# A change to a kernel

A Trainium2 kernel in Tile. Each change is traced through the code before it is run; then its result is given, and at the end why.

## The inputs

From the reference program:

~~~python
D_MODEL = 1024
BATCH = 1
SEQ = 256
DEPTH = 2
CTX_LEN = 256
GRID_W = 64
N_EVEN = (DEPTH + 1) // 2
N_ODD = DEPTH // 2
RMS_EPS = 1e-6
ADA_STD = 0.5 * D_MODEL ** -0.5
A_HEADS = 4
A_DK = 128
A_DV = 128
A_CHUNK = 64
A_WIDTH = A_HEADS * A_DV
B_GROUPS = 4
B_CH = 128
B_CHUNK = 128
B_WIDTH = B_GROUPS * B_CH
MIX_WIDTH = A_WIDTH + B_WIDTH
EVEN_IN = 3 * A_HEADS * A_DK + 2 * A_WIDTH + 2 * B_WIDTH
C_HEADS = 8
C_NOPE = 128
C_ROPE = 64
C_V = 128
C_QRANK = 384
C_KVRANK = 256
C_IN = C_QRANK + C_KVRANK + C_ROPE
Q_BLOCK = 128
ROPE_THETA = 10000.0
ATTN_SCALE = (C_NOPE + C_ROPE) ** -0.5
M_GROUPS = 4
M_PER_GROUP = 8
M_EXPERTS = M_GROUPS * M_PER_GROUP
M_TOPK = 2
M_FF = 512
M_ROWS = 256
kernel_name = 'hybrid_hgrn2_gmlp_mla_hmoe_dit'
_drawn_inputs = setup_inputs
def setup_inputs(seed: int = 0) -> dict:
    key = jax.random.key(seed)
    ks = iter(jax.random.split(key, 32))
    nrm = lambda shape, s: jax.random.normal(next(ks), shape, jnp.float32) * s
    gain = lambda shape: 1.0 + nrm(shape, 0.01)
    D = D_MODEL
    return {
        'x': nrm((BATCH, SEQ, D), 1.0),
        'c': nrm((BATCH, D), 1.0),
        'ctx': nrm((BATCH, CTX_LEN, D), 1.0),
        'c_ctx': nrm((D,), 1.0),
        'ada_w': nrm((DEPTH, D, 6 * D), ADA_STD),
        'ada_b': nrm((DEPTH, 6 * D), 0.01),
        'norm_mix_g': gain((DEPTH, D)),
        'norm_ffn_g': gain((DEPTH, D)),
        'ev_w_in': nrm((N_EVEN, D, EVEN_IN), D ** -0.5),
        'ev_lb_logits': nrm((N_EVEN + 1, A_HEADS * A_DK), 0.1),
        'ev_onorm_g': gain((N_EVEN, A_DV)),
        'ev_sgu_g': gain((N_EVEN, B_WIDTH)),
        'ev_w_s': nrm((N_EVEN, B_GROUPS, B_CHUNK, B_CHUNK), B_CHUNK ** -0.5),
        'ev_b_s': 1.0 + nrm((N_EVEN, B_GROUPS, B_CHUNK), 0.01),
        'ev_w_out': nrm((N_EVEN, MIX_WIDTH, D), MIX_WIDTH ** -0.5),
        'od_w_in': nrm((N_ODD, D, C_IN), D ** -0.5),
        'od_q_norm_g': gain((N_ODD, C_QRANK)),
        'od_w_uq': nrm((N_ODD, C_QRANK, C_HEADS * (C_NOPE + C_ROPE)), C_QRANK ** -0.5),
        'od_kv_norm_g': gain((N_ODD, C_KVRANK)),
        'od_w_ukv': nrm((N_ODD, C_KVRANK, C_HEADS * (C_NOPE + C_V)), C_KVRANK ** -0.5),
        'od_w_out': nrm((N_ODD, C_HEADS * C_V, D), (C_HEADS * C_V) ** -0.5),
        'moe_w_r1': nrm((DEPTH, D, M_GROUPS), D ** -0.5),
        'moe_b_r1': nrm((DEPTH, M_GROUPS), 0.01),
        'moe_w_r2': nrm((DEPTH, M_GROUPS, D, M_PER_GROUP), D ** -0.5),
        'moe_b_r2': nrm((DEPTH, M_GROUPS, M_PER_GROUP), 0.01),
        'moe_w_gu': nrm((DEPTH, M_EXPERTS, D, 2 * M_FF), D ** -0.5),
        'moe_w_dn': nrm((DEPTH, M_EXPERTS, M_FF, D), M_FF ** -0.5),
        'final_g': gain((D,)),
    }
def setup_inputs(seed=0):
    import zlib
    import numpy as np
    out = dict(_drawn_inputs(seed))
    spreads = {}
    factors = {'ctx': 2.858,
     'ada_b': 3.233,
     'norm_mix_g': 6.736,
     'norm_ffn_g': 5.628,
     'ev_lb_logits': 3.142,
     'ev_onorm_g': 8.0,
     'ev_sgu_g': 8.0,
     'ev_b_s': 8.0,
     'od_q_norm_g': 22.312,
     'od_kv_norm_g': 37.821,
     'moe_b_r1': 7.78,
     'moe_b_r2': 8.0,
     'final_g': 38.539}
    for name, (base, spread) in spreads.items():
        noise = np.random.default_rng([zlib.crc32(name.encode()), seed]).standard_normal(out[name].shape)
        drawn = base * np.exp(spread * noise) if base else spread * noise
        out[name] = __import__('jax').numpy.asarray(drawn.astype(out[name].dtype))
    for name, factor in factors.items():
        out[name] = (out[name] * factor).astype(out[name].dtype)
    return out
~~~

## The kernel

This version passes the check below. Parts that the changes do not touch are left out, as marked.

~~~python
from contextlib import ExitStack
import concourse.bass as bass
import concourse.tile as tile
from concourse import mybir
F32 = mybir.dt.float32
BF = mybir.dt.bfloat16
F32R = mybir.dt.float32r
I32 = mybir.dt.int32
AF = mybir.ActivationFunctionType
OP = mybir.AluOpType
AX = mybir.AxisListType
PSUM = bass.MemoryType.PSUM
DRAM = bass.MemoryType.DRAM
D = 1024
EPS = 1e-6
KC = 8
# ... lines 17 to 20 left out
def body(ctx, tc, I, out, dbg=None, stop=None):
    nc = tc.nc
    dbg = dbg or {}
    def open_wxa(l, n):
        wst = ExitStack()
        return wst, [wst.enter_context(tc.tile_pool(name=f"wxa{l}", bufs=n, side="right", reuse_waits="tile"))] * n
    consts = ctx.enter_context(tc.tile_pool(name="consts", bufs=1))
    wpa = ctx.enter_context(tc.tile_pool(name="wpa", bufs=2))
    wpb = ctx.enter_context(tc.tile_pool(name="wpb", bufs=2))
    dram = ctx.enter_context(tc.tile_pool(name="dram", bufs=1, space=DRAM))
    sm = ctx.enter_context(tc.tile_pool(name="sm", bufs=2))
    mm = nc.tensor.matmul
    tp = nc.tensor.transpose
    act = nc.scalar.activation
    V = nc.vector
# ... lines 36 to 39 left out
    xcp = ctx.enter_context(tc.tile_pool(name="xcp", bufs=1, reuse_waits="tile"))
    xx, xctx = consts.tile([128, 2, D], F32, name="xx"), xcp.tile([128, 2, D], F32, name="w")
    xs = [xx[:, 0], xx[:, 1], xctx[:, 0], xctx[:, 1]]
    for t in range(4):
        src = I["x"][0] if t < 2 else I["ctx"][0]
        nc.sync.dma_start(xs[t], src[(t % 2) * 128:(t % 2 + 1) * 128, :])
    iota = consts.tile([128, 128], F32, name="iota")
    nc.gpsimd.iota(iota, pattern=[[1, 128]], base=1, channel_multiplier=0, allow_small_or_imprecise_dtypes=True)
    ident = consts.tile([128, 128], F32, name="ident")
    nc.gpsimd.iota(ident, pattern=[[1, 128]], base=0, channel_multiplier=-1, allow_small_or_imprecise_dtypes=True)
    before = consts.tile([128, 128], BF, name="before")
    V.tensor_scalar(before, ident, 0.0, None, op0=OP.is_gt)
    V.tensor_scalar(ident, ident, 0.0, None, op0=OP.is_equal)
    ones = consts.tile([128, 128], BF, name="ones")
    V.memset(ones, 1.0)
    class Ps:
        def __init__(self, st, name, nacc, nbt, nad=0, ngu=0, ndn=0):
            self.pool = st.enter_context(tc.tile_pool(name=name, bufs=1, space=PSUM, reuse_waits="tile"))
            self.n = {"mm": nacc, "bt": nbt, "ad": nad, "gu": ngu, "dn": ndn}
# ... lines 59 to 65 left out
    def rsqrt(ss, n, inv, base=None):
# ... lines 67 to 69 left out
        if base is None:
# ... lines 71 to 75 left out
        V.tensor_tensor(a, y, y, op=OP.mult)
        V.tensor_tensor(a, a, v, op=OP.mult)
        V.tensor_scalar(a, a, -0.5, 1.5, op0=OP.mult, op1=OP.add)
        V.tensor_tensor(y, y, a, op=OP.mult)
# ... lines 80 to 82 left out
    def rstd_of(t, width, inv, junk=None):
        ss = sm.tile([128, 1], F32, name="ss", bufs=4)
        act(junk_of(width) if junk is None else junk, t, AF.Square, accum_out=ss)
        return rsqrt(ss, 1, inv)
    def split(src, H, L, eng=None):
        act(H, src, AF.Copy)
        (eng or V).tensor_tensor(L, src, H, op=OP.subtract)
    def mm3(out, lh, ll, rh, rl, start, stop):
        mm(out, lh, rh, start=start, stop=False, skip_group_check=True)
        mm(out, lh, rl, start=False, stop=False, skip_group_check=True)
        return mm(out, ll, rh, start=False, stop=stop, skip_group_check=True)
    def bcast_row(pool, src, n, name, eng=nc.scalar, **kw):
        t = pool.tile([128, n], F32, name=name, **kw)
        eng.dma_start(t, bass.AP(tensor=src.tensor, offset=src.offset, ap=[[0, 128], [1, n]]))
        return t
    def spread(dst, rows, Q, tag):
        for c in range(2):
            p = Q(tag, (128, 4, 128))
            for j in range(4):
                mm(p[:, j, :], ident[0:8, 4 * c + j, None].to_broadcast([8, 128]), rows, start=True, stop=True)
            act(dst[:, 512 * c:512 * c + 512], p.rearrange("p j n -> p (j n)"), AF.Copy)
    class Router:
        def __init__(self, l, NT, rs, cp, Q, eng=nc.gpsimd):
            self.l, self.NT, self.Q = l, NT, Q
            self.hs = [None] * NT
            self.mod = None
# ... lines 109 to 112 left out
            eng.dma_start(wr[:, :, 0:4], I["moe_w_r1"][l].rearrange("(p k) g -> p k g", k=KC))
            for g in range(4):
                eng.dma_start(wr[:, :, 8 * g + 8:8 * g + 16], I["moe_w_r2"][l, g].rearrange("(p k) e -> p k e", k=KC))
            b1, b2 = I["moe_b_r1"][l], I["moe_b_r2"][l]
            eng.dma_start(br[:, 0:4], bass.AP(tensor=b1.tensor, offset=b1.offset, ap=[[0, 128], [1, 4]]))
            eng.dma_start(br[:, 8:40], bass.AP(tensor=b2.tensor, offset=b2.offset, ap=[[0, 128], [1, 32]]))
# ... lines 119 to 131 left out
        def fold(self, cp):
            C, l = self.NT // 2, self.l
            col = cp.tile([128, C, 2, KC], F32, name="rcol")
            for c in range(C):
                nc.scalar.dma_start(col[:, c], mod[l, 3:5, c].rearrange("g (p k) -> p g k", k=KC))
# ... lines 137 to 139 left out
            for c in range(C):
# ... lines 141 to 143 left out
                V.tensor_tensor(wA, self.wr, col[:, c, 0, :, None].to_broadcast([128, KC, 40]), op=OP.mult)
                V.tensor_reduce(s1, wA.rearrange("p k e -> p e k"), axis=AX.X, op=OP.add)
                p = self.Q("bt")
                mm(p[:, 0:40], one, s1, start=True, stop=True)
                V.tensor_tensor(bS, p[:, 0:40], self.br, op=OP.add)
                V.tensor_tensor(wA, self.wr, col[:, c, 1, :, None].to_broadcast([128, KC, 40]), op=OP.mult)
                self.wA.append(wA)
                self.bS.append(bS)
        def half(self, t):
            ss = sm.tile([128, 1], F32, name="ss", bufs=4)
            act(junk_of(512), xs[t][:, 0:512], AF.Square, accum_out=ss)
            V.tensor_scalar(self.v0[:, t:t + 1], ss, 1.0 / D, EPS, op0=OP.mult, op1=OP.add)
        def tile(self, t):
            cp, Q, c = self.cp, self.Q, t // 2
            ss = sm.tile([128, 1], F32, name="ss", bufs=4)
            act(junk_of(512), xs[t][:, 512:1024], AF.Square, accum_out=ss)
            rstd = rsqrt(ss, 1, 1.0 / D, self.v0[:, t:t + 1])
            xT = self.hp.tile([128, KC, 128], F32, name=self.hn, bufs=2)
            xv = xs[t].rearrange("t (p k) -> t k p", k=KC)
            for kk in range(2):
                p = Q("bt", (128, 4, 128))
                for k in range(4):
                    tp(p[:, k, :], xv[:, kk * 4 + k, :], ident)
                act(xT[:, kk * 4:kk * 4 + 4, :], p, AF.Copy)
            pl = Q("bt")
            for k in range(KC):
                mm(pl[:, 0:40], xT[:, k, :], self.wA[c][:, k, :], start=k == 0, stop=k == KC - 1)
            V.scalar_tensor_tensor(self.lg[:, t, :], pl[:, 0:40], rstd, self.bS[c], op0=OP.mult, op1=OP.add)
            return rstd
        def rows(self, t, rstd, hs, A=None, S=None):
            self.hs[t] = hs
            if A is None:
# ... lines 176 to 179 left out
                h2 = self.hp.tile([128, D], F32, name=self.hn, bufs=2)
# ... lines 181 to 183 left out
            h2 = self.cp.tile([128, D], F32, name="h2", bufs=2)
# ... lines 185 to 189 left out
        def route(self, t0, t1):
# ... lines 191 to 194 left out
            def first_hot(x, m, name):
# ... lines 196 to 198 left out
                V.tensor_tensor(qf, x, m[:, :, None].to_broadcast(e), op=OP.is_equal)
                V.scalar_tensor_tensor(qf, qf, -16.0, self.io8[:, None, :].to_broadcast(e), op0=OP.mult, op1=OP.add)
                mn = small([5], name + "m").rearrange("p t g -> p (t g)")
                V.tensor_reduce(mn, qf, axis=AX.X, op=OP.min)
                V.tensor_tensor(qf, qf, mn[:, :, None].to_broadcast(e), op=OP.is_equal)
# ... lines 204 to 214 left out
            def chosen(dst, h):
                for i in range(NT):
                    V.tensor_tensor(dst[:, i].rearrange("p (g e) -> p g e", g=4), h[:, i, 1:5, :],
                                    h1[:, i, 0, 0:4, None].to_broadcast([128, 4, 8]), op=OP.mult)
            chosen(Mb[:, ts], hb)
            prk = Q("bt", (128, 4, 32))
            for i in range(NT):
                t = t0 + i
                mm(prk[:, i, :], before, Mb[:, t, :], start=i == 0, stop=t == 0, skip_group_check=True)
                for u in range(t):
                    mm(prk[:, i, :], ones, Mb[:, u, :], start=False, stop=u == t - 1, skip_group_check=True)
# ... lines 226 to 228 left out
            V.tensor_tensor(ge, lg[:, :, 0:4], m1[:, :, 0:1].to_broadcast([128, NT, 4]), op=OP.subtract)
# ... lines 230 to 240 left out
            V.tensor_tensor(w1, w1, gs.to_broadcast([128, NT, 5]), op=OP.mult)
            V.tensor_tensor(w2, w1, w2, op=OP.mult)
            for h, w in ((hb, w1), (h2, w2)):
                src = h1 if h is hb else h2
                V.tensor_tensor(h.rearrange("p t g e -> p (t g) e"), src.rearrange("p t g e -> p (t g) e"),
                                w.rearrange("p t g -> p (t g)")[:, :, None].to_broadcast([128, NT * 5, 8]), op=OP.mult)
            V.tensor_tensor(fl(hw), fl(hb), fl(h2), op=OP.add)
            chosen(self.wsel[:, ts], hw)
        def blocks(self, cp, Q):
            pc = Q("bt")
            for u in range(self.NT):
                mm(pc[:, 0:32], ones, self.Mb[:, u, :], start=u == 0, stop=u == self.NT - 1)
            nbm = cp.tile([128, 256], F32, name="hh", bufs=2).rearrange("p (e i) -> p e i", i=8)
            V.tensor_copy(nbm, pc[:, 0:32, None].to_broadcast([128, 32, 8]))
            V.tensor_tensor(nbm, nbm, self.thr[:, None, :].to_broadcast([128, 32, 8]), op=OP.is_gt)
# ... lines 256 to 259 left out
    mark = {}
    def load(src, pool, eng=nc.sync):
        r = []
        for i in range(src.shape[0] // 512):
            w = pool.tile([128, 4, src.shape[1]], F32, name="w")
            mark["load"] = eng.dma_start(w, src[i * 512:(i + 1) * 512, :].rearrange("(k p) n -> p k n", p=128))
            r.append(w)
        return r
    mod = dram.tile([2, 6, 2, D], F32, name="mod")
    def even_layer(HL, main):
        pst = ExitStack()
        P = Ps(pst, "ps0", 4, 3, 1)
        W_in, W_out = I["ev_w_in"][0], I["ev_w_out"][0]
        rs = main.enter_context(tc.tile_pool(name="rs0", bufs=1, reuse_waits="tile"))
        ast = ExitStack()
        ap = ast.enter_context(tc.tile_pool(name="ada", bufs=1))
        with ExitStack() as st:
            ep = st.enter_context(tc.tile_pool(name="early", bufs=1))
            mp = st.enter_context(tc.tile_pool(name="mix0", bufs=1))
            rst = ExitStack()
            rp = rst.enter_context(tc.tile_pool(name="raw", bufs=5, side="right", reuse_waits="tile"))
            crow = rp.tile([40, 128], F32, name="crow", bufs=1)
            for i, (src, n) in enumerate(((I["c"][0], 8), (I["c_ctx"], 8), (I["norm_mix_g"][0], 8), (I["ada_b"][0, 0:2 * D], 16))):
                nc.scalar.dma_start(crow[8 * i:8 * i + n, :], src.rearrange("(k p) -> k p", p=128))
            cst = ap.tile([128, KC, 32], F32, name="cst")
            V.memset(cst, 0.0)
            pc = P("bt")
            tp(pc[:, 0:40], crow, ident[0:40, 0:40])
            ce = ep.tile([128, 40], F32, name="ce")
            act(ce[:, 0:16], pc[:, 0:16], AF.Exp, scale=-1.0)
            sigmoid_of(ce[:, 0:16])
            V.tensor_tensor(cst[:, :, 0:2], pc[:, 0:16].rearrange("p (c k) -> p k c", c=2),
                            ce[:, 0:16].rearrange("p (c k) -> p k c", c=2), op=OP.mult)
            V.tensor_copy(ce[:, 16:40], pc[:, 16:40])
            gmix, bcol = ce[:, 16:24], ce[:, 24:40]
            sbi = ap.tile([24, 24, 2], F32, name="sbi")
            nc.gpsimd.iota(sbi, pattern=[[1, 24], [0, 2]], base=0, channel_multiplier=-1,
                           allow_small_or_imprecise_dtypes=True)
            V.tensor_scalar(sbi, sbi, 0.0, None, op0=OP.is_equal)
            blk = ep.tile([128, 128], F32, name="blk")
            V.memset(blk, 0.0)
            V.memset(blk[0:64, 0:64], 1.0)
            V.memset(blk[64:128, 64:128], 1.0)
            jp = ep.tile([128, 128], F32, name="jp")
            nc.gpsimd.iota(jp, pattern=[[1, 128]], base=0, channel_multiplier=-1, allow_small_or_imprecise_dtypes=True)
            tri = {}
            for nm, op in (("inc0", OP.is_ge), ("inc1", OP.is_le), ("sfx0", OP.is_lt), ("sfx1", OP.is_gt)):
                tri[nm] = ep.tile([128, 128], F32R if nm[0] == "s" else F32, name=nm)
# ... lines 308 to 352 stand in the diff
            dg = rp.tile([128, 4, 128], F32, name="diag", bufs=1)
# ... lines 354 to 360 stand in the diff
                       start=True, stop=True)
                if k % 2:
                    act(raw[k], p, AF.Copy)
# ... lines 364 to 381 stand in the diff
                                    op0=OP.mult, op1=OP.add)
                    split(raw[k][:, cs_], hH[c][:, k, :], hL[c][:, k, :])
            def tok(a, k, t):
                return a[t // 2][:, k, (t % 2) * 128:(t % 2 + 1) * 128]
            def load_head(h, pool):
                r = []
                for i in range(2):
                    w = pool.tile([128, 4, 4, 128], F32, name="w")
                    for part in range(4):
                        nc.sync.dma_start(w[:, :, part, :],
                                          W_in[i * 512:(i + 1) * 512, part * 512 + h * 128:part * 512 + (h + 1) * 128]
# ... lines 393 to 409 stand in the diff
            def proj(aH, aL, nxt, pre=None):
                w = ahead.pop(0)
                acc = [P("mm") for _ in range(4)]
                for k in range(KC):
                    if pre is not None:
                        pre(k)
                    WH = mp.tile([128, 512], F32R, name="WH", bufs=4)
                    WL = mp.tile([128, 512], F32R, name="WL", bufs=4)
                    split(w[k // 4][:, k % 4, :], WH, WL)
                    for t in range(4):
                        mm3(acc[t], tok(aH, k, t), tok(aL, k, t), WH, WL, k == 0, k == KC - 1)
                    between(k, nxt, pre is not None)
                return acc
            def evac(t, dst, p):
                act(dst, p, AF.Copy) if t % 2 else V.tensor_copy(dst, p)
            ada_ahead()
            acc = proj(hH, hL, lambda: load_head(0, wpa), modulated)
            rst.close()
            gst = ExitStack()
            gp = gst.enter_context(tc.tile_pool(name="gla", bufs=1, side="right", reuse_waits="tile"))
            lb = gp.tile([128, 512], F32, name="lb")
            olb = gp.tile([128, 512], F32, name="olb")
            with tc.issue_after(mark["load"].ins):
                ong = bcast_row(mp, I["ev_onorm_g"][0], 128, "ong", eng=nc.sync)
                l0 = bcast_row(gp, I["ev_lb_logits"][0], 512, "qT", bufs=2, eng=nc.sync)
                l1 = bcast_row(gp, I["ev_lb_logits"][1], 512, "qT", bufs=2, eng=nc.sync)
                sgug = bcast_row(mp, I["ev_sgu_g"][0], 512, "sgug", eng=nc.sync)
                bsr = mp.tile([4, 128], F32, name="bsr")
                nc.sync.dma_start(bsr, I["ev_b_s"][0])
                wsr = gp.tile([128, 4, 128], F32, name="q")
                nc.sync.dma_start(wsr, I["ev_w_s"][0].rearrange("g t s -> t g s"))
                R = Router(0, 4, rs, ap, P, nc.sync)
            sg = mp.tile([128, 4, 512], F32, name="sg")
            for t in range(4):
                evac(t, sg[:, t, :], acc[t])
            for t in range(4):
# ... lines 446 to 450 left out
                nc.gpsimd.tensor_tensor(sv_, sv_, ong[:, None, :].to_broadcast([128, 4, 128]), op=OP.mult)
            pws = P("bt")
            for g in range(4):
                tp(pws[:, g * 128:(g + 1) * 128], wsr[:, g, :], ident)
            wsT = mp.tile([128, 4, 128], F32, name="wsT")
            V.tensor_copy(wsT.rearrange("p g t -> p (g t)"), pws)
            pbs = P("bt")
            tp(pbs[:, 0:4], bsr, ident[0:4, 0:4])
# ... lines 459 to 471 left out
            def head_proj(h, nxt):
                w = ahead.pop(0)
                acc = [P("mm") for _ in range(4)]
                for k in range(KC):
                    WH = mp.tile([128, 512], F32R, name="WH", bufs=4)
                    WL = mp.tile([128, 512], F32R, name="WL", bufs=4)
# ... lines 478 to 488 left out
                pq = P("bt")
                for t in range(4):
                    tp(pq[:, t * 128:(t + 1) * 128], q[:, t, :], ident)
                qT = gp.tile([128, 512], F32, name="qT", bufs=2)
                act(qT, pq, AF.Copy)
                H[h] = (qT, f, v)
            catO = mp.tile([128, 4, 512], F32, name="catO")
            def gla(h):
                qT, f, v = H.pop(h)
# ... lines 498 to 501 left out
                V.tensor_tensor(f8, f8, olb[:, None, hs].to_broadcast([128, 8, 128]), op=OP.mult)
                V.tensor_tensor(f8, f8, lb[:, None, hs].to_broadcast([128, 8, 128]), op=OP.add)
                lf = gp.tile([128, 4, 2, 128], F32, name="lf")
                act(lf.rearrange("p t d n -> p (t d n)"), ff, AF.Ln)
                kk = f
                V.tensor_scalar(ff, ff, -1.0, 1.0, op0=OP.mult, op1=OP.add)
                qd, kd, kt, S, dec = {}, {}, {}, {}, {}
                for d in range(2):
                    pb = P("bt")
# ... lines 511 to 521 left out
                    pk = P("bt")
                    for t in range(4):
                        tp(pk[:, t * 128:(t + 1) * 128], kk[:, t, d, :], ident)
                    V.tensor_tensor(kd[d], kd[d], pk, op=OP.mult)
                    px = P("bt", (128, 4, 128))
                    lH = gp.tile([128, 4, 128], F32R, name="lH")
                    lL = gp.tile([128, 4, 128], F32R, name="lL")
                    act(lH, lf[:, :, d, :], AF.Copy)
# ... lines 530 to 534 left out
                    nc.gpsimd.tensor_tensor(kt[d], kt[d], kk[:, :, d, :], op=OP.mult)
                for d in range(2):
                    psc = P("bt", (128, 4, 128))
# ... lines 538 to 540 left out
                    V.copy_predicated(am[d], tri[f"inc{d}"].bitcast(I32)[:, None, :].to_broadcast([128, 4, 128]), psc)
# ... lines 542 to 545 left out
                for d in range(2):
                    S[d] = gp.tile([128, 7, 128], F32, name=f"S{d}")
                    pd = [P("bt", (128, 4, 128)) for _ in range(2)]
                    for i in range(7):
                        t, hf = order[d][i]
                        sl = slice(64 * hf, 64 * hf + 64)
                        mm(pd[hf][:, i // 2, :], kt[d][sl, t, :], v[sl, t, :], start=True, stop=True)
                    for i in range(7):
                        t, hf = order[d][i]
                        if i == 0:
                            V.tensor_copy(S[d][:, 0, :], pd[hf][:, 0, :])
                        else:
                            V.scalar_tensor_tensor(S[d][:, i, :], S[d][:, i - 1, :], dec[d][:, t * 2 + hf:t * 2 + hf + 1],
                                                   pd[hf][:, i // 2, :], op0=OP.mult, op1=OP.add)
                po = P("bt", (128, 4, 128))
                for t in range(4):
                    mm(po[:, t, :], as_[:, t, :], v[:, t, :], start=t == 0, stop=False, skip_group_check=True)
                for i in range(1, 8):
                    for d in range(2):
                        t, hf = order[d][i]
                        mm(po[64 * hf:64 * hf + 64, t, :], qd[d][:, t * 128 + 64 * hf:t * 128 + 64 * hf + 64],
                           S[d][:, i - 1, :], start=False, stop=i == 7, skip_group_check=True)
# ... lines 568 to 572 left out
                V.tensor_tensor(o2, po, rstd[:, :, None].to_broadcast([128, 4, 128]), op=OP.mult)
                V.tensor_tensor(o2, o2, sg[:, :, hs], op=OP.mult)
                pt = P("bt")
                for t in range(4):
                    tp(pt[:, t * 128:(t + 1) * 128], o2[:, t, :], ident)
                act(catO[:, h, :], pt, AF.Copy)
# ... lines 579 to 595 left out
            head_proj(0, lambda: load_head(1, wpa))
# ... lines 597 to 600 left out
            for h in range(1, 4):
                gla(h - 1)
                head_proj(h, (lambda: load(W_in[:, 3072:3584], wpa)) if h == 3 else (lambda: load_head(h + 1, wpa)))
# ... lines 604 to 607 left out
            acc = proj(hH, hL, lambda: load(W_in[:, 2560:3072], wpa))
# ... lines 609 to 611 left out
            for t in range(4):
# ... lines 613 to 621 left out
                pv = P("bt", (128, 4, 128))
                for g in range(4):
                    mm(pv[:, g, :], wsT[:, g, :], gv[:, g * 128:(g + 1) * 128], start=True, stop=True)
                V.tensor_tensor(sv[:, t].rearrange("p (g c) -> p g c", g=4), pv,
                                bsc[:, :, None].to_broadcast([128, 4, 128]), op=OP.add)
            acc = proj(hH, hL, lambda: load(W_out[:, 0:512], wpa))
# ... lines 628 to 630 left out
            ahead.append(load(W_out[:, 512:1024], wxa[-1]))
            cH += [HL.tile([128, KC, 256], F32R, name=f"hH{c}") for c in range(2)]
            cL += [HL.tile([128, KC, 256], F32R, name=f"hL{c}") for c in range(2)]
            for t in range(4):
# ... lines 635 to 637 left out
                pt = P("bt", (128, 4, 128))
                for g in range(4):
                    tp(pt[:, g, :], gu[:, g * 128:(g + 1) * 128], ident)
                evac(t, sv[:, t].rearrange("p (g c) -> p g c", g=4), pt)
            w = ahead.pop(0)
            acc0 = [P("mm") for _ in range(4)]
            for k in range(KC):
                cat_split(k)
                WH = mp.tile([128, 512], F32R, name="WH", bufs=4)
                WL = mp.tile([128, 512], F32R, name="WL", bufs=4)
                split(w[k // 4][:, k % 4, :], WH, WL)
                for t in range(4):
                    mm3(acc0[t], tok(cH, k, t), tok(cL, k, t), WH, WL, k == 0, k == KC - 1)
                if k in (1, 4) and adaq:
                    ada_next()
        with ExitStack() as st:
            cp = st.enter_context(tc.tile_pool(name="out0", bufs=1, reuse_waits="tile"))
            R.cp = R.hp = cp
            R.hn = "h2T"
            def residual(t, half, p):
                hs = slice(half * 512, (half + 1) * 512)
                if t % 2 == 0:
                    g_ = mod[0, 2, t // 2]
                    gates[half] = cp.tile([128, 512], F32, name="gate", bufs=2)
                    nc.scalar.dma_start(gates[half], bass.AP(tensor=g_.tensor, offset=g_.offset + half * 512,
                                                            ap=[[0, 128], [1, 512]]))
                y = cp.tile([128, 512], F32, name="ymix", bufs=2)
                V.tensor_tensor(y, p, gates[half], op=OP.mult)
                (V if half else nc.gpsimd).tensor_tensor(xs[t][:, hs], xs[t][:, hs], y, op=OP.add)
            gates = {}
            R.fold(cp)
            ada_ahead(wpa)
            for t in range(4):
                residual(t, 0, acc0[t])
            rows, w, WH, WL = {}, ahead[0], [], []
            for t in range(4):
                c = t // 2
                if t % 2 == 0:
                    rows[c] = (bcast_row(cp, mod[0, 4, c], D, "rA"), bcast_row(cp, mod[0, 3, c], D, "rS"))
                acc = P("mm")
                for k in range(KC):
                    if t == 0:
                        WH.append(cp.tile([128, 512], F32R, name=f"WH{k}"))
                        WL.append(cp.tile([128, 512], F32R, name=f"WL{k}"))
                        split(w[k // 4][:, k % 4, :], WH[k], WL[k])
                    mm3(acc, tok(cH, k, t), tok(cL, k, t), WH[k], WL[k], k == 0, k == KC - 1)
# ... lines 684 to 691 stand in the diff
                ada_next()
        ast.close()
        pst.close()
        return wst, wxa, R
    def moe(R, wxa, nwb, out=None):
        l, NT, cm, wsel, nb, nx, hs = R.l, R.NT, R.cm, R.wsel, R.nb, R.nx, R.hs
        with ExitStack() as st:
            mo = st.enter_context(tc.tile_pool(name=f"moe{l}", bufs=1, reuse_waits="tile"))
            Q = Ps(st, f"psm{l}", 0, 1, 3, 2, 2)
            gate = [bcast_row(mo, mod[l, 5, c], D, f"gt{c}", eng=nc.gpsimd) for c in range(NT // 2)]
            if out is not None:
                fgr = mo.tile([8, 128], F32, name="fgr")
                nc.gpsimd.dma_start(fgr, I["final_g"].rearrange("(k p) -> k p", p=128))
            wxb = st.enter_context(tc.tile_pool(name=f"wxb{l}", bufs=nwb, reuse_waits="tile"))
            n_load = 6 * NE
            if l == 0:
                turn = [wpb] * 2 + [wpa] * 2 + wxa + [wxb] * nwb
                turn = [turn[(i - n_load) % len(turn)] for i in range(len(turn))]
            else:
                turn = [wpb] * 2 + [wpa] * 2 + wxa + [xcp] + [wxb] * nwb
            loads = []
            def load_to(n):
                for i in range(len(loads), min(n, n_load)):
                    p, j = divmod(i, 12)
                    e, j, src = (2 * p + j // 4, j % 4, I["moe_w_gu"]) if j < 8 else (2 * p + (j - 8) // 2, j % 2, I["moe_w_dn"])
                    w = turn[i % len(turn)].tile([128, 2, D], F32, name="w")
                    if i >= n_load - 4:
                        c = (i - n_load + 4) // 2
                        v = w.rearrange("p k (h n) -> p (k h) n", h=2)
                        for e in range(2):
                            nc.sync.dma_start(v[:, 2 * e:2 * e + 2],
                                              src[l, NE - 2 + e, j * 256:(j + 1) * 256, c * 512:(c + 1) * 512]
                                              .rearrange("(k p) n -> p k n", p=128))
                        loads.append(v)
                        continue
                    nc.sync.dma_start(w, src[l, e, j * 256:(j + 1) * 256, :].rearrange("(k p) n -> p k n", p=128))
                    loads.append(w)
            def onehots(places, io, name="P", bufs=1):
                a, n = places.shape[2], io.shape[1]
                P = mo.tile([128, NT, a * n], F32R, name=name, bufs=bufs)
                V.tensor_tensor(P.rearrange("p t (a n) -> p t a n", a=a),
                                io[:, None, None, :].to_broadcast([128, NT, a, n]),
                                places[:, :, :, None].to_broadcast([128, NT, a, n]), op=OP.is_equal)
                return P
            def weigh(P, b, weights):
# ... lines 737 to 739 left out
                V.tensor_tensor(Pw.rearrange("p t (a n) -> p t a n", a=a),
                                P[:, :, 128 * b:128 * b + 128].bitcast(F32).rearrange("p t (a n) -> p t a n", a=a),
                                weights[:, :, :, None].to_broadcast([128, NT, a, n]), op=OP.mult)
                return Pw
            def gather(P, xT, q0=0, q1=4):
                n = P.shape[2]
                m = 512 // n
                for cb in range(2 * q0 // m, 2 * q1 // m):
                    px = Q("ad", (128, m, n))
                    for j in range(m):
                        k = cb * m + j
                        for i in range(2 * NT):
                            t, part = divmod(i, 2)
                            mm(px[:, j, :], hs[t][:, part, 128 * k:128 * k + 128], P[:, t, :],
                               start=i == 0, stop=i == 2 * NT - 1)
                    if R.mod is None:
                        if cb % 2:
                            act(xT[:, cb * m:cb * m + m], px, AF.Copy)
# ... lines 758 to 760 left out
                    for j in range(m):
                        k = cb * m + j
                        S, A = [R.mod[:, g, k:k + 1] for g in range(2)]
# ... lines 764 to 767 left out
            def back(Pw):
                pt = Q("bt", (128, 4, 128))
                for t in range(NT):
                    tp(pt[:, t, :], Pw[:, t, :], ident)
                ws = mo.tile([128, 1], F32, name="ws", bufs=2)
                act(junk_of(NT * 128), pt[:, 0:NT, :].rearrange("p t n -> p (t n)"), AF.Copy, accum_out=ws)
                PT = mo.tile([128, NT, 128], F32R, name="PT", bufs=2)
                V.tensor_scalar(PT, pt[:, 0:NT, :], 0.0, None, op0=OP.is_gt)
                return PT, ws
# ... lines 777 to 795 left out
            def turned(h):
                ph = Q("bt", (128, 2, 2, 2, CAP))
                for par in range(2):
                    for j in range(2):
                        tp(ph[:, par, j].rearrange("p c s -> p (c s)"), h[par][:, j * 128:(j + 1) * 128], ident)
                r = []
                for par in range(2):
                    hT = mo.tile([128, 2, 2, CAP], F32, name="hT", bufs=2)
                    act(hT.rearrange("p c j s -> p j c s"), ph[:, par], AF.Copy)
                    r.append(hT)
# ... lines 806 to 817 left out
            def finish(hT, w, PT, ws, fg):
                py = [Q("dn") for _ in range(2)]
                z = [[Q(n) for n in ("gu", "ad")] for _ in range(2)]
                o_ = mo.tile([128, 2, D], F32, name="xT", bufs=1)
# ... lines 822 to 824 left out
                for c in range(2):
                    cs_ = slice(c * 512, (c + 1) * 512)
                    for t in range(2):
                        mm(z[t][c], ident, xs[t][:, cs_], start=True, stop=False, skip_group_check=c == 0)
# ... lines 829 to 832 left out
                    y.append(yy[:, c])
                    V.scalar_tensor_tensor(y[c], py[c], ws, gate[0][:, cs_], op0=OP.mult, op1=OP.mult)
# ... lines 835 to 837 left out
                for c in range(2):
                    cs_ = slice(c * 512, (c + 1) * 512)
                    for t in range(2):
                        if c:
                            mm(z[t][c], PT[:, t, :].bitcast(F32), y[c], start=False, stop=True)
                        else:
                            for part in range(2):
                                mm(z[t][c], PT[:, t, :], y0[:, part], start=False, stop=part == 1, skip_group_check=True)
                    for t in range(2):
# ... lines 847 to 849 left out
                        if c == 0:
                            V.tensor_scalar(v0[:, t:t + 1], ss, 1.0 / D, EPS, op0=OP.mult, op1=OP.add)
                            continue
                        rstd = rsqrt(ss, 1, 1.0 / D, v0[:, t:t + 1])
                        V.tensor_scalar(o[t], o[t], rstd, None, op0=OP.mult)
                        (nc.sync, nc.scalar)[t].dma_start(out[0, t * 128:(t + 1) * 128, :], o[t])
            def settle(hT, w, PT, ws):
                py = [Q("dn") for _ in range(2)]
                ysx = mo.tile([128, 2, 2, 512], F32, name="xT", bufs=1)
                for c in range(2):
# ... lines 860 to 865 left out
                    for i in range(2):
                        y = ys[:, i]
                        V.scalar_tensor_tensor(y, py[c], ws, gate[i][:, cs_], op0=OP.mult, op1=OP.mult)
# ... lines 869 to 876 left out
                        for t in (2 * i, 2 * i + 1):
                            cb = Q("ad")
# ... lines 879 to 881 left out
            def down(hT, wd, ws):
# ... lines 883 to 891 left out
                for c in range(2):
                    act(y[c][:, 0], py[c], AF.Identity, scale=ws)
                    V.scalar_tensor_tensor(y[c][:, 1], py[c], ws, y[c][:, 0], op0=OP.mult, op1=OP.subtract)
                return y
            def combine(pend, n0=0, n1=2 * NT):
                for n in range(n0, n1 if pend else n0):
                    c, t = divmod(n, NT)
                    cb = Q("ad")
# ... lines 900 to 906 left out
            def overflow(n):
# ... lines 908 to 920 left out
                with tc.For_i(0, n, 1):
# ... lines 922 to 938 left out
                    for src, dst in ((cm, cme), (wsel, we)):
                        V.tensor_tensor(tmp, src, oh[:, None, :].to_broadcast([128, NT, 32]), op=OP.mult)
# ... lines 941 to 943 left out
                    def chunk(src, j):
                        w = wpa.tile([128, 2, D], F32, name="w")
                        nc.sync.dma_start(w, src[l][bass.ds(eb, 1), j * 256:(j + 1) * 256, :]
                                          .rearrange("e (k p) n -> p (e k) n", p=128))
                        return w
                    P = onehots(cme, iota, "y0", 2)
                    xT = mo.tile([128, 8, 128], F32, name="y1", bufs=2)
                    gather(P, xT)
                    PT, ws = back(weigh(P, 0, we))
                    h = gate_up_both(xT, lambda j: chunk(I["moe_w_gu"], j))
                    hT = turned(h)
                    y = down(hT, lambda j: [chunk(I["moe_w_dn"], j)] * 2, ws)
# ... lines 956 to 963 left out
            def step(p):
# ... lines 965 to 971 left out
                if more:
                    P = one_hots((p + 1) // 2)
# ... lines 974 to 986 left out
                PT, ws = back(Pw)
                if p < last:
                    pend.append((down(hT, lambda j: (w[8 + j], w[10 + j]), ws), PT))
                elif out is None:
                    settle(hT, w[8:], PT, ws)
                else:
                    finish(hT, w[8:], PT, ws, fg)
            P = one_hots(0)
# ... lines 995 to 1003 left out
            while turn[i % len(turn)] is not wpa:
# ... lines 1005 to 1009 left out
            with tc.manual_schedule(engines=pes):
                for p in range(MID[l] + 1, NP):
                    if p == last and out is not None:
                        fg = mo.tile([128, D], F32, name="y1", bufs=2)
                        spread(fg, fgr, Q, "bt")
                    step(p)
    def odd_layer(HL, main):
        rs = main.enter_context(tc.tile_pool(name="rs1", bufs=1, reuse_waits="tile"))
        with ExitStack() as st:
            lp = st.enter_context(tc.tile_pool(name="mla", bufs=1, reuse_waits="tile"))
            Q = Ps(st, "psa", 4, 4)
            R = Router(1, 2, rs, lp, Q)
            W_in = I["od_w_in"][0]
            wa, wb = load(W_in[:, 0:384], wpa), load(W_in[:, 384:704], wpb)
            cs = lp.tile([128, 2, 2, 128], F32, name="cs")
            nc.gpsimd.dma_start(cs, I["rope"].rearrange("(t p) a n -> p t a n", p=128))
            rows = lp.tile([53, 128], F32, name="mrow")
            nc.gpsimd.dma_start(rows[48:51, :], I["od_q_norm_g"][0].rearrange("(k p) -> k p", p=128))
            nc.gpsimd.dma_start(rows[51:53, :], I["od_kv_norm_g"][0].rearrange("(k p) -> k p", p=128))
            nc.gpsimd.dma_start(rows[0:32, :], mod[1, 0:2].rearrange("g c (k p) -> (g c k) p", p=128))
            for g in range(2):
                nc.gpsimd.dma_start(rows[32 + 8 * g:40 + 8 * g, :], mod[1, 3 + g, 0].rearrange("(k p) -> k p", p=128))
            pm = Q("bt")
            tp(pm[:, 0:53], rows, ident[0:53, 0:53])
            gcol = lp.tile([128, 5], F32, name="gcol")
            V.tensor_copy(gcol, pm[:, 48:53])
            cols = lp.tile([128, 2, 2, KC], F32, name="mcol")
            V.tensor_copy(cols.rearrange("p g c k -> p (g c k)"), pm[:, 0:32])
            R.mod = rs.tile([128, 2, KC], F32, name="rmod")
            V.tensor_copy(R.mod.rearrange("p g k -> p (g k)"), pm[:, 32:48])
# ... lines 1040 to 1053 left out
            with tc.tile_pool(name="inp", bufs=2, reuse_waits="tile") as ip:
# ... lines 1055 to 1117 left out
            with tc.tile_pool(name="att", bufs=1, reuse_waits="tile") as at:
# ... lines 1119 to 1129 left out
                for g in range(4):
# ... lines 1131 to 1158 left out
                    for h in range(2):
# ... lines 1160 to 1173 left out
                        for t in range(2):
# ... lines 1175 to 1182 left out
                            P = at.tile([128, 4, 128], F32, name="P", bufs=2)
# ... lines 1184 to 1197 left out
            with tc.tile_pool(name="rt1", bufs=1, reuse_waits="tile") as R.cp, \
                    tc.tile_pool(name="out1", bufs=1, reuse_waits="tile") as cp:
# ... lines 1200 to 1202 left out
                ws = [load(I["od_w_out"][0][:, half * 512:(half + 1) * 512], (wpa, wpb)[half]) for half in range(2)]
# ... lines 1204 to 1209 left out
                for k in range(KC):
                    kn = kp.tile([128, 2, 512], F32R, name="kn")
                    WH, WL = kn[:, 0], kn[:, 1]
# ... lines 1213 to 1220 left out
                for t in range(2):
                    tq = slice(t * 128, (t + 1) * 128)
                    acc = Q("mm")
                    for k in range(KC):
                        if t == 0:
                            WH.append(cp.tile([128, 512], F32R, name=f"WH{k}"))
                            WL.append(cp.tile([128, 512], F32R, name=f"WL{k}"))
# ... lines 1228 to 1230 left out
                    rstds.append(R.tile(t))
# ... lines 1232 to 1244 left out
    with ExitStack() as main:
        HL = main.enter_context(tc.tile_pool(name="hl1", bufs=1, side="right", reuse_waits="tile"))
        R = odd_layer(HL, main)
# ... lines 1248 to 1253 left out
def rope_table():
    import numpy as np
    half, grid_w, seq = 32, 64, 256
# ... lines 1257 to 1263 left out
def kernel(**inputs):
# ... lines 1265 to 1268 left out
    arrays, I = {}, {}
    for name in _INS + ["rope"]:
        a = rope_table() if name == "rope" else np.ascontiguousarray(inputs[name])
        arrays[f"in_{name}_dram"] = a
        I[name] = nc.dram_tensor(f"in_{name}_dram", a.shape, mybir.dt.from_np(a.dtype), kind="ExternalInput").ap()
# ... lines 1274 to 1279 left out
~~~

## The check

Each version is built for the chip and then run in the instruction-level simulator with its race detector on. The run must end, and the outputs must be finite and agree with the reference within bounds. A version can fail by a data race, a semaphore race, a deadlock, NaN or inf, wrong values, a read of memory that it has not written, or a refusal by the build. The simulator fills memory that was never written with NaN and refuses most reads of bytes that still belong to an earlier tile. Tile gives a tile its slot at its first write; tiles of one tag take their slots in the order in which the code first writes them, while other ready work may be reordered; a deadlock over slots is found when the kernel is built.

## Change 1, to the kernel above

~~~diff
--- before.py
+++ after.py
@@ -308,45 +308,71 @@
                 V.scalar_tensor_tensor(tri[nm], jp, 0.0, blk, op0=op, op1=OP.mult)
             adab = ap.tile([24, 512], F32, name="adab")
             nc.gpsimd.dma_start(adab, I["ada_b"].rearrange("l (c n) -> (l c) n", n=512))
-            gain = ap.tile([128, 3, 2, 128], F32, name="gain")
+            gain = ap.tile([128, 2, 512], F32, name="gain")
             V.memset(gain, 0.0)
-            gains = {(1, 1): 0, (0, 4): 1, (1, 4): 2}
-            for (l, g), i in gains.items():
-                src = I["norm_mix_g" if g == 1 else "norm_ffn_g"][l]
-                for j in range(4):
-                    nc.gpsimd.dma_start(gain[32 * j:32 * j + 2, i], bass.AP(tensor=src.tensor, offset=src.offset + j * 128,
-                                                                            ap=[[0, 2], [512, 2], [1, 128]]))
-            def ada_load(l, c, pool):
-                return load(I["ada_w"][l][:, c * 512:(c + 1) * 512], pool, nc.gpsimd if l and c >= 12 else nc.sync)
-            def ada_chunk(l, c, w, cols=None):
-                g, half = divmod(c, 2)
+            gains = {(1, 0): (64, 0), (0, 2): (0, 0), (1, 2): (0, 1)}
+            for (l, q), (p0, i) in gains.items():
+                src = I["norm_ffn_g" if q else "norm_mix_g"][l]
+                for j in range(2):
+                    nc.gpsimd.dma_start(gain[p0 + 32 * j:p0 + 32 * j + 2, i], bass.AP(tensor=src.tensor, offset=src.offset + j * 512,
+                                                                                      ap=[[0, 2], [1, 512]]))
+            def first_load(u, pool):
+                ws = []
+                for i in range(2):
+                    w = pool.tile([128, 4, 2, 256], F32, name="w")
+                    for g in range(2):
+                        c0 = g * D + 256 * u
+                        mark["load"] = nc.sync.dma_start(w[:, :, g], I["ada_w"][0][i * 512:(i + 1) * 512, c0:c0 + 256]
+                                                         .rearrange("(k p) n -> p k n", p=128))
+                    ws.append(w)
+                return ws
+            def first_unit(w, pc):
                 pa = P("ad")
                 for k in range(KC):
                     for j in range(4):
-                        mm(pa[32 * j:32 * j + 32, 0:128], cst[:, k, :], w[k // 4][:, k % 4, j * 128:(j + 1) * 128],
-                           start=k == 0, stop=cols is not None and k == KC - 1, skip_group_check=True)
-                r = ap.tile([128, 128], F32, name="ada_r", bufs=2)
-                if cols is not None:
-                    act(r, pa[:, 0:128], AF.Copy)
-                    tp(cols[:, c, :], r, ident)
+                        mm(pa[32 * j:32 * j + 32, 0:128], cst[:, k, :], w[k // 4][:, k % 4, j // 2, (j % 2) * 128:(j % 2 + 1) * 128],
+                           start=k == 0, stop=k == KC - 1, skip_group_check=True)
+                r = ap.tile([128, 512], F32, name="ada_r", bufs=1)[:, 0:128]
+                act(r, pa[:, 0:128], AF.Copy)
+                tp(pc, r, ident)
+            def ada_load(l, q, i, pool):
+                ws = []
+                for k in (2 * i, 2 * i + 1):
+                    w = pool.tile([128, 2048], F32, name="w")
+                    mark["load"] = nc.sync.dma_start(w, I["ada_w"][l][k * 128:(k + 1) * 128, q * 2048:(q + 1) * 2048])
+                    ws.append(w)
+                return ws
+            def ada_part(l, q, i, w):
+                if i == 0:
+                    bank[0] = P("ad")
+                pa = bank[0]
+                for kk in range(2):
+                    for j in range(4):
+                        mm(pa[32 * j:32 * j + 32, :], cst[:, 2 * i + kk, :], w[kk][:, j * 512:(j + 1) * 512],
+                           start=i + kk == 0, stop=False, skip_group_check=True)
+                if i < 3:
                     return
                 for j in range(4):
-                    mm(pa[32 * j:32 * j + 2, 0:128], sbi[:, l * 12 + c, :], adab[:, j * 128:(j + 1) * 128],
+                    mm(pa[32 * j:32 * j + 2, :], sbi[:, l * 12 + 4 * q + j, :], adab,
                        start=False, stop=True, skip_group_check=True)
-                if (l, g) in gains:
-                    V.scalar_tensor_tensor(r, pa[:, 0:128], 1.0, gain[:, gains[l, g], half], op0=OP.add, op1=OP.mult)
+                r = ap.tile([128, 512], F32, name="ada_r", bufs=1)
+                if (l, q) in gains:
+                    p0, n = gains[l, q]
+                    V.scalar_tensor_tensor(r[p0:p0 + 64], pa[p0:p0 + 64], 1.0, gain[p0:p0 + 64, n], op0=OP.add, op1=OP.mult)
+                    act(r[64 - p0:128 - p0], pa[64 - p0:128 - p0], AF.Copy)
                 else:
-                    act(r, pa[:, 0:128], AF.Copy)
+                    act(r, pa, AF.Copy)
                 for j in range(4):
-                    nc.gpsimd.dma_start(mod[l, g, :, half * 512 + j * 128:half * 512 + (j + 1) * 128],
-                                        r[32 * j:32 * j + 2, :])
+                    nc.gpsimd.dma_start(mod[l, 2 * q + j // 2, :, (j % 2) * 512:(j % 2 + 1) * 512], r[32 * j:32 * j + 2, :])
+            bank = [None]
             hH = [HL.tile([128, KC, 256], F32R, name=f"hH{c}") for c in range(2)]
             hL = [HL.tile([128, KC, 256], F32R, name=f"hL{c}") for c in range(2)]
-            first, w0 = {}, []
-            for hf in range(2):
-                for g in range(2):
-                    first[2 * g + hf] = ada_load(0, 2 * g + hf, wpb if (hf, g) == (1, 0) else rp)
-                w0 += load(W_in[hf * 512:(hf + 1) * 512, 2048:2560], wpa)
+            w0 = []
+            first = [first_load(0, rp)]
+            w0 += load(W_in[0:512, 2048:2560], wpa)
+            first += [first_load(1, rp), first_load(2, wpb)]
+            w0 += load(W_in[512:1024, 2048:2560], wpa)
+            first.append(first_load(3, rp))
             ahead = [w0]
             raws = [mp.tile([128, 4, 512], F32, name=n) for n in ("sg", "catO")]
             raw = [raws[k // 4][:, k % 4, :] for k in range(KC)]
@@ -354,7 +380,7 @@
             dg0 = rp.tile([128, D], BF, name="sq", bufs=1)
             for t in range(4):
                 V.tensor_scalar(dg[:, t, :], ident, rstd_of(xs[t], D, 1.0 / D, dg0), None, op0=OP.mult)
-            for k in range(KC):
+            def raw_block(k):
                 p = P("mm")
                 for t in range(4):
                     mm(p[:, t * 128:(t + 1) * 128], xs[t][:, k * 128:(k + 1) * 128], dg[:, t, :],
@@ -364,18 +390,25 @@
                 else:
                     V.tensor_copy(raw[k], p)
             pcol = P("bt", (128, 4, 128))
-            cols = [ep.tile([128, 2, 4, 2], F32, name=f"cols{hf}") for hf in range(2)]
-            def first_cols(hf):
-                for g in range(2):
-                    ada_chunk(0, 2 * g + hf, first[2 * g + hf], pcol)
-                    V.tensor_tensor(cols[hf][:, g], pcol[:, 2 * g + hf].rearrange("p (b x) -> p b x", x=32)[:, :, 0:2],
-                                    bcol[:, g * 8 + hf * 4:g * 8 + hf * 4 + 4, None].to_broadcast([128, 4, 2]), op=OP.add)
-                V.scalar_tensor_tensor(cols[hf][:, 1], cols[hf][:, 1], 1.0,
-                                       gmix[:, 4 * hf:4 * hf + 4, None].to_broadcast([128, 4, 2]), op0=OP.add, op1=OP.mult)
+            cols = [ep.tile([128, 2, 2, 2], F32, name=f"cols{u}") for u in range(4)]
+            bv, gv_ = bcol.rearrange("p (g k) -> p g k", g=2), gmix
+            def first_cols(u):
+                first_unit(first[u], pcol[:, u])
+                V.tensor_tensor(cols[u], pcol[:, u].rearrange("p (g b x) -> p g b x", g=2, x=32)[:, :, :, 0:2],
+                                bv[:, :, 2 * u:2 * u + 2, None].to_broadcast([128, 2, 2, 2]), op=OP.add)
+                V.scalar_tensor_tensor(cols[u][:, 1], cols[u][:, 1], 1.0,
+                                       gv_[:, 2 * u:2 * u + 2, None].to_broadcast([128, 2, 2]), op0=OP.add, op1=OP.mult)
             def modulated(k):
-                if k % 4 == 0:
-                    first_cols(k // 4)
-                co = cols[k // 4][:, :, k % 4]
+                if k == 0:
+                    for i in range(4):
+                        raw_block(i)
+                    first_cols(0)
+                elif k in (2, 4):
+                    raw_block(k + 2)
+                    raw_block(k + 3)
+                if k % 2 == 0 and k < 6:
+                    first_cols(k // 2 + 1)
+                co = cols[k // 2][:, :, k % 2]
                 for c in range(2):
                     cs_ = slice(256 * c, 256 * c + 256)
                     V.tensor_scalar(raw[k][:, cs_], raw[k][:, cs_], co[:, 1, c:c + 1], co[:, 0, c:c + 1],
@@ -393,17 +426,17 @@
                                           .rearrange("(k p) n -> p k n", p=128))
                     r.append(w)
                 return r
-            todo = [(0, c) for c in range(4, 12)] + [(1, c) for c in range(12)]
+            todo = [(l, q, i) for l, q in ((0, 1), (0, 2), (1, 0), (1, 1), (1, 2)) for i in range(4)]
             adaq = []
             def ada_ahead(pool=wpb):
                 if todo:
-                    l, c = todo.pop(0)
-                    adaq.append((l, c, ada_load(l, c, pool)))
+                    t = todo.pop(0)
+                    adaq.append((*t, ada_load(*t, pool)))
             def ada_next():
-                ada_chunk(*adaq.pop(0))
+                ada_part(*adaq.pop(0))
                 ada_ahead()
             def between(k, nxt, first=False):
-                if k in ((4, 6) if first else (1, 4)) and adaq:
+                if k in ((6,) if first else (1, 3, 6)) and adaq:
                     ada_next()
                 if k == 4 and nxt is not None:
                     ahead.append(nxt())
@@ -684,8 +717,9 @@
                 R.half(t)
                 residual(t, 1, acc)
                 rstd = R.tile(t)
-                if t == 3:
+                if t == 2:
                     R.route(0, 3)
+                elif t == 3:
                     R.route(3, 4)
                 R.rows(t, rstd, HL.tile([128, 2, D], F32R, name=("hH0", "hL0", "hH1", "hL1")[t]), *rows[c])
             while adaq:
~~~

### Trace

**Step 1. Hunks in order.**
- a. `gain` becomes [128, 2, 512], filled by six DMAs on the gpsimd queue. `gains` is keyed by (l, q).
- b. `first_load`/`first_unit` replace the layer-0 chunk path. Tiles are [128,4,2,256] under tag "w", bank tag "ad", and `ada_r` becomes [128,512] with bufs=1.
- c. `ada_load`/`ada_part` take 2048 columns by 256 rows. One "ad" bank is kept open over four parts through `bank[0]`.
- d. Load order of `first` and `w0` changes, over pools rp (5 slots), wpb (2) and wpa (2).
- e. The loop over k becomes `raw_block(k)`, still using `P("mm")`.
- f. `cols` becomes four tiles. `modulated` now calls `raw_block` at k = 0, 2, 4 and `first_cols` at k = 0, 2, 4.
- g. `todo` holds 20 four-field entries, and the `between` trip points change.
- h. `R.route(0, 3)` moves to t == 2.

**Step 2. Hunk a, indices.** q covers g = 2q and 2q+1, and j//2 selects between them. (1,0) needs g=1, so j = 2,3, partitions 64 to 127, p0=64. (0,2) and (1,2) need g=4, so j = 0,1 and p0=0. Slot 0 is shared by disjoint partition halves. The source offset `j * 512` with `[[0, 2], [1, 512]]` fills a [2,512] destination. The two evacuations touch `r[p0:p0 + 64]` and `r[64 - p0:128 - p0]`, which together make 128 rows without overlap. Indices agree.

**Step 3. Hunk b, layer-0 unit.** Unit u takes columns 256u to 256u+255 of g=0 and g=1. j = 0..3 gives (g, block) = (j//2, j%2), landing at partitions 32j to 32j+31. After the transpose, columns 32j and 32j+1 of `pcol[:, u]` hold the two conditions. The view "p (g b x)" with g=2, x=32 gives b=2, and [:, :, :, 0:2] is [128,2,2,2], matching `cols[u]`. The bias slice `bv[:, :, 2 * u:2 * u + 2]` picks k = 2u, 2u+1. Each of the four `start=k == 0` matmuls writes a different 32-partition quadrant. The Trainium skill's page on PSUM says the clear acts per bank and per written quadrant, so they do not erase one another.

**Step 4. Hunk c, the open bank.** Does another "ad" tile come between parts 0 and 3? `first_unit` takes `P("ad")`, but its last call is at k=4 (`first_cols(3)`), and the first `ada_next` in `proj` is at k=6. `fold` uses "bt". Printed users leave the bank alone. For part 0, kk=0 has start true in each quadrant. The other matmuls, including the K=24 bias row with `sbi[:, l * 12 + 4 * q + j, :]`, use start=False onto set bits. 512 fp32 columns fill exactly one bank.

**Step 5. Hunk g, is `mod` written before it is read?** `fold` reads `mod[0, 3:5]`, so the eight parts of (0,1) and (0,2) must precede it. The first `proj` gives 1, two later `proj` calls give 3 each, and the W_out loop up to 2. That is 9 even with nothing from `head_proj`, whose inner lines are left out. With three each from the four heads, the 20 entries run out in the W_out loop, where `and adaq` guards the pop. `while adaq` drains any rest before `pst.close()`.

**Step 6. Hunk d, weight slots.** rp receives first[0] (2 tiles), first[1] (2), first[3] (2), so six over five slots. The sixth waits for the matmuls of `first_unit(0)`, which need only first[0], `cst` and "ad". wpb holds first[2], and the (0,1,0) load waits for `first_unit(2)` at k=2. Both w0 halves are issued on the sync queue ahead of these waits (the second half sits before first[3]). No cycle arises among weight slots.

**Step 7. Hunks e and f, PSUM slots of "mm".** `P = Ps(pst, "ps0", 4, 3, 1)` gives "mm" 4, "bt" 3, "ad" 1, which is 8 banks and all of PSUM. Previously all eight raw blocks ran before `proj`, each evacuated by its own copy. Now `proj` makes `acc = [P("mm") for _ in range(4)]` and then calls `pre(k)`.
- k=0: `raw_block(0..3)` writes four "mm" tiles, each released by `act` or `tensor_copy` into `raw[k]`. `first_cols(0)` and `first_cols(1)` follow. Then `mm3(acc[t], ...)` for t = 0..3 first writes the accumulators, so they own all four slots.
- k=1: accumulation only.
- k=2: `modulated` reaches `raw_block(k + 2)`, that is `p = P("mm")` for block 4. It needs a fifth "mm" slot while acc[0..3] are live.

Can an accumulator be released first? Its last write is at k=7 and its reader is `evac(t, sv...)`-style code after `proj` returns, namely `evac(t, sg[:, t, :], acc[t])`.

**Step 8. Correction and follow-up.** The evacuation destination is `sg` only; the "sv" form in step 7 was a slip. Could k=4..7 finish without block 4? The k=4 matmuls read `hH[c][:, 4, :]`, written by `split(raw[k][:, cs_], ...)` from `raw[4]`, which `raw_block(4)` writes first. So block 4 needs a slot freed by acc's evacuation, that evacuation needs the k=4 matmuls, and those need block 4.

Could reordering help? First writes within one tag keep code order, so block 4 stays behind the four accumulators. Were slots given in creation order instead, the accumulators would precede even block 0, and the cycle would still exist. The three "bt" banks do not serve tag "mm". The body of the `Ps` call is left out, but its count table prints 4 for "mm", and no ninth bank exists.

**Step 9. Hunk h and space.** At t=2, logits for tiles 0 to 2 have been written by `R.tile`, and `route(0, 3)` reads only those. `gain` grows by 1 KiB and `ada_r` by 1 KiB per partition, small growth whose total cannot be formed from the print.

**Step 10. Weighing.** Index maps, flags and DRAM order hold in the printed lines. The slot cycle at k=2 of the first `proj` exists on every schedule: four live accumulators occupy all "mm" banks, and a fifth tile that they depend on asks for one. The forecast is a deadlock over slots, found when the kernel is built.

Verdict before the run: it deadlocks (chance of passing: 4 in 100).

### Result

The version deadlocked.

~~~text
DeadlockException: Deadlock detected!
Tile w_8751 (needed by I-8752, InstDMACopy from kernel.py::761) is waiting for a slot of tag 'w' (without tag= or offset=, a tile's tag is its name) of pool 'xcp' (bufs=1); all of that tag's slots are held by w_74.
Tile mm_398 (needed by I-399, InstMatmult from kernel.py::386) is waiting for a slot of tag 'mm' (without tag= or offset=, a tile's tag is its name) of pool 'ps0' (bufs=4); all of that tag's slots are held by mm_250, mm_251, mm_252, mm_253.
Tile w_856 (needed by I-857, InstDMACopy from kernel.py::424) is waiting for a slot of tag 'w' (without tag= or offset=, a tile's tag is its name) of pool 'wpa' (bufs=2); all of that tag's slots are held by w_564, w_569.
Tile WH_752 (needed by I-754, InstActivation from kernel.py::88) is waiting for a slot of tag 'WH' (without tag= or offset=, a tile's tag is its name) of pool 'mix0' (bufs=4); all of that tag's slots are held by WH_548, WH_580, WH_602, WH_637.
Tile w_3681 (needed by I-3682, InstDMACopy from kernel.py::761) is waiting for a slot of tag 'w' (without tag= or offset=, a tile's tag is its name) of pool 'wpb' (bufs=2); all of that tag's slots are held by w_3558, w_3560.
If the tiles on a line above must be live at the same time, raise bufs= for their tag or give some of them another tag.
  line 1309, in kernel: with tile.TileContext(nc, schedule_with_timeline_sim=True) as tc:
~~~

## Trying a fix

Steps 7 and 8 found it: `mm_398` is `raw_block(4)`'s tile, waiting on the accumulators `mm_250` to `mm_253`, which fill "mm" (bufs=4). Blocks 4 to 7 need banks outside that tag; "bt" has three, and only `pcol` stays live there.

~~~diff
--- before.py
+++ after.py
@@ -382,5 +382,5 @@
                 V.tensor_scalar(dg[:, t, :], ident, rstd_of(xs[t], D, 1.0 / D, dg0), None, op0=OP.mult)
             def raw_block(k):
-                p = P("mm")
+                p = P("mm" if k < 4 else "bt")
                 for t in range(4):
                     mm(p[:, t * 128:(t + 1) * 128], xs[t][:, k * 128:(k + 1) * 128], dg[:, t, :],
~~~

Blocks 0 to 3 release their "mm" banks before the accumulators; blocks 4 to 7 rotate through the two "bt" banks beside `pcol`, each freed by its copy into `raw[k]`. `pcol` is first written earlier, at k=0, so no new cycle arises. What remains is hidden: a left-out user of the "ad" bank while it is open across four parts, or the 2 KiB growth of `gain` and `ada_r`. The other waits in the message likely follow from the first. Chance of passing: 83 in 100.

The patched version passed the check.

The run confirms that moving blocks 4 to 7 off "mm" breaks the cycle, and the passing check rules out the hidden faults the forecast feared; the patched version was not run on a chip. The patch cures the fault for the check and keeps the interleaving, giving up only that these blocks share "bt" with `pcol`. Running the blocks before `proj` would also break the cycle, at the cost of the interleaving. No run tested the other hunks alone.

## Why change 1 failed

Live tiles of a tag cannot exceed its count, and first writes within a tag keep code order, so a tile that is first written after the holders of every slot, and that all of them need before they can be released, must not need a slot of that tag. The rule comes from the section on the check. The earlier kernel ran all eight blocks in `for k in range(KC):` before `proj`, so each block's tile was released before the accumulators were written.

On a chip. The build stops while the instructions are being ordered, so no program exists and nothing reaches a chip.

The trace in hindsight. The forecast was right, by the real cause. Step 7 decided it and step 8 closed the loop through `raw[4]`. Two statements are false. Step 1g gives `todo` four-field entries, but each is `(l, q, i)`, three fields; the fourth, the loaded tiles, is added in `adaq`. The other is step 7's "`evac(t, sv...)`-style code", which step 8 corrects. The counts of 8 banks, 9 and 20 ada parts, and six tiles over five rp slots recount correctly.

Step 9's claim that `route(0, 3)` "reads only those" rests partly on left-out lines, and step 5's total on the left-out `head_proj` body. The failing result alone does not reach either; the patched version keeps both unchanged, and it passed the simulator check.

To carry over. When work that takes a temporary PSUM tile is moved from before a loop into it, count the slots of its tag against the accumulators live across the loop. Check whether those accumulators need the temporary's result before they can be released.
